# A change to a kernel

A Trainium2 kernel in raw Bass. Each change is traced through the code before it is run; then its result is given, and at the end why.

## The inputs

From the reference program:

~~~python
D_MODEL = 1024
BATCH = 1
SEQ = 512
DEPTH = 2
N_META = 16
NORM_EPS = 1e-6
SSM_D_INNER = 2 * D_MODEL
SSM_HEAD_DIM = 64
SSM_HEADS = SSM_D_INNER // SSM_HEAD_DIM
SSM_GROUPS = 4
SSM_HEADS_PER_GROUP = SSM_HEADS // SSM_GROUPS
SSM_STATE = 128
SSM_CONV = 4
SSM_CHUNK = 256
SSM_CONV_DIM = SSM_D_INNER + 2 * SSM_GROUPS * SSM_STATE
SSM_IN_DIM = SSM_D_INNER + SSM_CONV_DIM + SSM_HEADS
SB_HEAD_DIM = 64
SB_HEADS = D_MODEL // SB_HEAD_DIM
SB_WIDTH = SB_HEADS * SB_HEAD_DIM
SB_Q_BLOCK = 128
D_FF = 256 * ((8 * D_MODEL // 3 + 255) // 256)
FFN_CONV = 3
CHUNK = 64
LEFT_CHUNKS = 8
BAND = LEFT_CHUNKS + 1
ATTN_HEAD_DIM = 64
ATTN_HEADS = D_MODEL // ATTN_HEAD_DIM
MAX_REL = 256
DN_HEAD_DIM = 128
DN_HEADS = D_MODEL // DN_HEAD_DIM
DN_WIDTH = DN_HEADS * DN_HEAD_DIM
CONV_K = 4
D_FF_2 = 4 * D_MODEL
EPS = 1e-6
N_MIXERS = 2
N_ATTN_LAYERS = (DEPTH + 1) // 2
N_DN_LAYERS = DEPTH // 2
_drawn_inputs = setup_inputs
def setup_inputs(seed=0):
    out = dict(first_inputs(seed))
    for name, value in second_inputs(seed + 1).items():
        if name != "x":
            out[name + "_2"] = value
    return out
def setup_inputs(seed=0):
    import zlib
    import numpy as np
    out = dict(_drawn_inputs(seed))
    spreads = {}
    factors = {'kv_norm': 4.79,
     'sb_norm': 8.0,
     'ffn_norm': 2.884,
     'ffn_conv_b': 2.796,
     'attn_norm_2': 8.0,
     'attn_rel_bias_2': 4.111,
     'dn_norm_2': 3.619,
     'dn_head_norm_2': 6.276,
     'mlp_norm_2': 3.118,
     'final_norm_2': 2.872}
    for name, (base, spread) in spreads.items():
        noise = np.random.default_rng([zlib.crc32(name.encode()), seed]).standard_normal(out[name].shape)
        drawn = base * np.exp(spread * noise) if base else spread * noise
        out[name] = jnp.asarray(drawn.astype(out[name].dtype))
    for name, factor in factors.items():
        out[name] = (out[name] * factor).astype(out[name].dtype)
    return out
~~~

## The kernel

This version passes the check below. Parts that the changes do not touch are left out, as marked.

~~~python
from contextlib import ExitStack
import concourse.bass as bass
from concourse import mybir
F32 = mybir.dt.float32
F32R = mybir.dt.float32r
ACT = mybir.ActivationFunctionType
ALU = mybir.AluOpType
AX = mybir.AxisListType.X
P = 128
D = 1024
KT = D // P
META = 16
SEQ = 512
LA = META + SEQ
ROW = 576
# ... lines 16 to 55 left out
SLAB0, TILE0, TILES, KGS = {}, {}, {}, {}
# ... lines 57 to 67 left out
LBLK = [(128 * i, min(P, LA - 128 * i), LA - 128 * i) for i in range(5)]
LOFF = [0, 528, 928, 1200, 1344]
LT_IN = SEQ + 4
LPK = 1360
LBANK = [[(0, 0, 0, 256), (1, 0, 256, 272)], [(2, 0, 128, 400)], [(3, 0, 256, 272)],
         [(3, 272, 384, 144)], [(3, 416, 512, 16)]]
SBANK = [[(0, 0, 0, 416), (1, 400, 416, 112)], [(1, 0, 128, 400)], [(2, 0, 256, 272)],
         [(2, 272, 384, 144)], [(2, 416, 512, 16)]]
def build_program(nc, slabs, params, x_in, rel_in, consts_in, out):
    ctx = ExitStack()
    with ctx:
        sems = {}
        def S(name):
            if name not in sems:
                sems[name] = ctx.enter_context(nc.semaphore(name))
            return sems[name]
# ... lines 84 to 92 left out
        def sb(name, *shape, dt=F32, at=None):
            return place(name, [P, *shape], dt, at)[0]
# ... lines 95 to 100 left out
        A_SIZE = 2 * KT * ROW * 4
# ... lines 102 to 107 left out
        B, B0 = place("mix_b", [P, 5, D])
# ... lines 109 to 124 left out
        neg_tri = cst[:, 2 * P:3 * P]
# ... lines 126 to 128 left out
        pad, PAD_AT = place("conv_in", [P, 2, 3 + LA])
# ... lines 130 to 133 left out
        C_SIZE = nc.sbuf_usable_end - C0
        ps = ctx.enter_context(nc.psum_tensor("ps", [P, 8, 512], F32))
        def scratch(prefix, start, size):
            at = [start]
            def take(name, *shape, dt=F32):
                at[0] = (at[0] + 31) // 32 * 32
                n = 4
                for s in shape:
                    n *= s
                at[0] += n
                assert at[0] <= start + size, (prefix, name, at[0] - start - size)
                return sb(prefix + name, *shape, dt=dt, at=at[0] - n)
# ... lines 146 to 161 left out
            return S("tile_taken"), 2 + TILE0[NORM_AFTER[n]] + kt + 1
        def slab_hi(act, s, i=0):
            n = s + AHEAD
            act.wait_ge(S(f"w_loaded{n % RING}"), 16 * (n // RING + 1) + 16 * i)
            act.activation(w_high[:, n % RING, :], w_raw[:, n % RING, :], ACT.Copy).then_inc(S("w_hi"), 1)
        def slab_lo(dve, s, i=0):
            n = s + AHEAD
            dve.wait_ge(S("w_hi"), n + 1 + 4 * i)
            dve.tensor_tensor(w_low[:, n % RING, :], w_raw[:, n % RING, :],
                              w_high[:, n % RING, :].bitcast(F32), ALU.subtract).then_inc(S("w_lo"), 1)
# ... lines 172 to 192 left out
                    pe.wait_ge(S("tile_taken"), t0 + j // kgs + 1 + (4 // kgs) * i)
# ... lines 194 to 221 left out
        def blocks_pe(pe, s, bank, hi, lo, b0, b1, k0, start, stop, T=LA):
# ... lines 223 to 241 left out
                pe.wait_ge(S("tile_taken"), t0 + j + 1)
# ... lines 243 to 247 left out
                pe.wait_ge(S("tile_taken"), t0 + j + 1)
# ... lines 249 to 251 left out
        def take_scaled(dve, name, j, i, dst, T, scale=None):
# ... lines 253 to 258 left out
            op.then_inc(S("tile_taken"), 1)
# ... lines 260 to 262 left out
            dve.wait_ge(S("tile_taken"), taken(name, j, i))
# ... lines 264 to 293 left out
                                  ALU.add).then_inc(S("tile_taken"), 1)
# ... lines 295 to 461 left out
                                             rstd[:, 0:SEQ], ALU.max, ALU.mult).then_inc(S("tile_taken"), 1)
                    if j:
                        hid_lo(j - 1, i)
                    dve.wait_ge(S("tile_taken"), taken(name, j, i))
# ... lines 466 to 477 left out
                    act.wait_ge(S("tile_taken"), taken(name, j, i))
# ... lines 479 to 488 left out
        def softplus_dve(dve, sem, base, act_sem, act_val, x, bias, e, l, u, m, dst, first=1, last=9):
# ... lines 490 to 507 left out
        def scaled_stage_dve(dve, name, dst, T, scale=None):
# ... lines 509 to 529 left out
        def vtok_pe(pe, src, T, sem, base, first, bank=4):
# ... lines 531 to 540 left out
        def vtok_dve(dve, dst, T, first, bank=4):
# ... lines 542 to 547 left out
        take = scratch("ssd_", PAD_AT, nc.sbuf_usable_end - PAD_AT)
# ... lines 549 to 551 left out
        take = scratch("ssdc_", C0, C_SIZE)
# ... lines 553 to 557 left out
        take = scratch("ssda_", A0, A_SIZE)
# ... lines 559 to 561 left out
        take = scratch("ssdb_", B0 + 8 * LA * 4, 5 * D * 4 - 8 * LA * 4)
# ... lines 563 to 590 left out
        def packed(i, t):
            return LOFF[i] + t - LBLK[i][0]
# ... lines 593 to 608 left out
        def ssd_pe(pe):
# ... lines 610 to 614 left out
                pe.wait_ge(S("tile_taken"), Z_T + j + 1)
# ... lines 616 to 695 left out
            def out_tile(w):
                r, u = w // KT, w % KT
                if u == 0:
                    pe.wait_ge(S("hg_lo"), 4 * r + 4)
                if u % 2 == 0:
                    pe.wait_ge(S("w_lo"), OUT_S + w // 2 + 1)
                mm = blocks_pe(pe, OUT_S + w // 2, out_at(w), hg_hi, hg_lo, 4 * (u % 2), 4 * (u % 2) + 4, 4 * r, True, True)
                mm.then_inc(S("slab_done") if u % 2 else S("even_tile"), 1)
# ... lines 704 to 716 left out
            pe.wait_ge(S("tile_taken"), tiles_out("z"))
# ... lines 718 to 742 left out
                    slot_taken = (S("tile_taken"), 2 + OUT_T + hh - FIRST_OUT + 1)
# ... lines 744 to 756 left out
                    pe.wait_ge(S("tile_taken"), OUT_T + w + 1)
# ... lines 758 to 761 left out
        def ssd_act(act):
# ... lines 763 to 777 left out
                act.wait_ge(S("tile_taken"), taken("z", j, 0))
                act.activation(z_t[:, j, :], z_t[:, j, :], ACT.Silu).then_inc(S("z_silu"), 1)
            def factors():
# ... lines 781 to 784 left out
                act.activation(v, v, ACT.Exp).then_inc(S("ssd_split"), 1)
            def decay(hh):
# ... lines 787 to 789 left out
                for i in range(4):
                    op = act.activation(dec[:, hh % 4, P * i:P * i + P], ps[:, bc_bank(hh), P * i:P * i + P], ACT.Exp,
                                        bias=a_neg[:, i, hh:hh + 1])
# ... lines 793 to 798 left out
            def decay_into(p):
# ... lines 800 to 804 left out
                act.activation(into[:, p % 2, :], ps[:, E_BANK, 0:LA - P], ACT.Exp).then_inc(S("ssd_exp"), 1)
            def group_factor(g, b0):
# ... lines 807 to 813 left out
                act.activation(rstd[:], rstd[:], ACT.Exp, scale=-0.5).then_inc(S("ssd_grs"), 1)
            def group_hi(g, f):
                t = 4 * g + f
                act.wait_ge(S("hg_full"), t + 1)
                act.activation(hg_hi[:, t, :], X[:, t, :], ACT.Copy).then_inc(S("hg_hi"), 1)
            def take_prep(g, k):
# ... lines 820 to 830 left out
                act.activation(dst, src, ACT.Copy).then_inc(S("ssd_prep_taken"), 1)
# ... lines 832 to 839 left out
            for j in range(XT):
                if j:
                    slab_hi(act, Z0 + j)
                if j == 2:
                    act.preload_act_table_set("natural_log_exp_and_others")
                    softplus_act(act, sem, 0, dt_in[R2, :], col("ssd_dt_bias", 0, R2), row_e, row_l)
                    act.activation(nega[R2, :], col("ssd_a_log", 0, R2), ACT.Exp).then_inc(sem, 1)
                    for rows, k in ((R32, 0), (R_LO, SSM_HEADS), (R_NONE, 0)):
                        act.activation(pick_r[rows, :], ident[rows, k:k + SSM_HEADS], ACT.Copy)
                    act.activation(sel_r[:], ident, ACT.Copy).then_inc(S("ssd_split"), 1)
                if j == 7:
# ... lines 851 to 854 left out
                    act.activation(ln_rows, ln_rows, ACT.Ln).then_inc(S("ssd_split"), 1)
# ... lines 856 to 905 left out
        def ssd_dve(dve):
# ... lines 907 to 920 left out
            def decay_rows():
# ... lines 922 to 934 left out
                dve.tensor_scalar(later_r[:], causal, 1.0, BIG, ALU.subtract, ALU.mult).then_inc(S("ssd_split"), 1)
# ... lines 936 to 939 left out
                dve.tensor_tensor(last_rows, head.rearrange("p (h o) -> p h o", o=1).to_broadcast((SSM_HEADS, SSM_HEADS, META)),
                                  a_rows[R32, SEQ:LA].rearrange("p (o t) -> p o t", o=1)
                                  .to_broadcast((SSM_HEADS, SSM_HEADS, META)), ALU.mult).then_inc(S("ssd_scan"), 1)
# ... lines 943 to 947 left out
            def tokens():
                dve.wait_ge(S("ssd_rows_t"), 1)
                dve.tensor_copy(a_tok[:, 0:4, :].rearrange("p a b -> p (a b)"), ps[:, 7, 0:128])
                dve.tensor_copy(a_tok[0:META, 4, :], ps[0:META, 7, 128:160]).then_inc(S("ssd_tok"), 1)
# ... lines 952 to 963 left out
                dve.tensor_tensor(corner[0:META, :, :], corner[0:META, :, :],
                                  later_r[0:META, 0:META].bitcast(F32).rearrange("p (o t) -> p o t", o=1)
                                  .to_broadcast((META, SSM_HEADS, META)), ALU.add).then_inc(S("ssd_tok"), 1)
# ... lines 967 to 983 left out
            def weights(hh):
                g = hh // HPG
                dve.wait_ge(S("ssd_exp"), bc_no(hh))
                if hh % HPG == 0:
                    dve.wait_ge(S("ssd_prep_taken"), PREPS * g + CB + 1)
                d = dec[:, hh % 4, :]
                dve.tensor_tensor(d, d, cbm[:, g % 2, :], ALU.mult).then_inc(S("ssd_m"), 1)
# ... lines 991 to 1011 left out
            def group_lo(g, f):
                t = 4 * g + f
                dve.wait_ge(S("hg_hi"), t + 1)
                dve.tensor_tensor(hg_lo[:, t, :], X[:, t, :], hg_hi[:, t, :].bitcast(F32),
                                  ALU.subtract).then_inc(S("hg_lo"), 1)
            def add_out(w):
                if w % 2:
                    dve.wait_ge(S("slab_done"), OUT_S + w // 2 + 1)
                else:
                    dve.wait_ge(S("even_tile"), w // 2 + 1)
                b, u = out_at(w), w % KT
                dve.tensor_tensor(cut(h[:, u, :], LA), ps[:, b:b + 2, 0:264], cut(h[:, u, :], LA),
                                  ALU.add).then_inc(S("tile_taken"), 1)
# ... lines 1025 to 1090 left out
        def ssd_pool(pool):
# ... lines 1092 to 1117 left out
                        weigh(g + 1, c)
                for f in (1, 2, 3):
                    add_square(g, f)
# ... lines 1121 to 1129 stand in the diff
        SP_SPLIT = ((sp_hi1[:, LOFF[2] - LOFF[1]:LOFF[4] - LOFF[1]], LOFF[2], LOFF[4], 0),
                    (sp_hi1[:, 0:LOFF[2] - LOFF[1]], LOFF[1], LOFF[2], 1),
                    (sp_hi0[:, 416:LOFF[1]], 416, LOFF[1], 1),
                    (sp_hi0[:, 0:416], 0, 416, 2))
        run_t = {1: sb("sb_run1", LBLK[1][2], at=SQA_AT), 2: sb("sb_run2", LBLK[2][2], at=RVAR_AT),
                 3: sb("sb_run3", LBLK[3][2], at=RVAR_AT + 4 * LBLK[2][2])}
        q_swap = sb("sb_q_swap", LA - P, at=CST_AT + 4 * 12 * P)
        o_hi = sb("o_hi", KT, LA, dt=F32R, at=X0)
        o_lo = sb("o_lo", KT, LA, dt=F32R, at=X0 + KT * LA * 4)
        SB_PARTS = [((4, 3, 2), ((4, 2, 416, 512, 16), (3, 2, 272, 384, 144), (2, 2, 0, 256, 272)),
                     ((P, 2, 0, LOFF[2], 416), (META, 2, 416, LOFF[4], 16)),
                     ((P, LOFF[2], LOFF[4]), (META, LOFF[4], LPK))),
                    ((1,), ((1, 1, 0, 128, 400), (0, 1, 400, 416, 112)),
                     ((P, 1, 0, LOFF[1], 400), (P, 1, 400, 416, 112)), ((P, 416, LOFF[2]),)),
                    ((0,), ((0, 0, 0, 0, 416),), ((P, 0, 0, 0, 416),), ((P, 0, 416),))]
        NH = 16
        SV, TV0 = SLAB0["vq"], TILE0["vq"]
        def sb_base(hh):
            return 2 + 3 * (hh % 2)
        def k_swap(f):
            c = P * ((f + 4) % KT)
            return B[:, 0:2, c:c + P]
        def v_tile(f):
            return TV0 + 3 * f
        def q_tile(f):
            return TV0 + 3 * f + (1 if f < 2 else 2)
        def vt_tile(f):
            return TV0 + 3 * f + (2 if f < 2 else 1)
        def vt_bank(f):
# ... lines 1159 to 1164 stand in the diff
                s = SV + 2 * f
                if half == 0:
                    pe.wait_ge(S("w_lo"), s + 1)
                    if f == 0:
# ... lines 1169 to 1174 stand in the diff
            def q_half(f, half, bank):
                s = SV + 2 * f + 1
                if half == 0:
                    pe.wait_ge(S("w_lo"), s + 1)
                    if f == 0:
                        pe.wait_ge(S("tile_taken"), q_tile(0) + 1)
                    else:
                        pe.wait_ge(S("tile_taken"), 2 + q_tile(f))
                    pe.wait_ge(S("x_lo"), 32)
                mm = blocks_pe(pe, s, bank, mh, ml, 4 * half, 4 * half + 4, 4 * half, half == 0, half == 1)
                if half:
                    mm.then_inc(S("slab_done"), 1)
            def v_transposes(f):
                pe.wait_ge(S("tile_taken"), 2 + v_tile(f) + 1)
                for i, (s0, n, _) in enumerate(LBLK):
                    mm = pe.transpose(ps[0:n, vt_bank(f) + i // 4, P * (i % 4):P * (i % 4) + P], X[:, 15, s0:s0 + n], ident[:])
                mm.then_inc(S("sb_vt"), 1)
            def logits(hh):
# ... lines 1193 to 1199 stand in the diff
                def block(i, piece, start):
                    s0, n, _ = LBLK[i]
                    bk, c, t, m = SBANK[i][piece]
                    if i in (1, 2):
                        k, q = k_swap(f)[other, i - 1, :], q_swap[other, t - P:t - P + m]
                    else:
                        k, q = X[own, f, s0:s0 + n], X[own, 8 + f, t:t + m]
                    if i == 4 and f < KT - 1:
                        n, k = P, X[own, f:f + 2, :].rearrange("p a t -> p (a t)")[:, s0:s0 + P]
                    return pe.matmul(ps[0:n, b0 + bk, c:c + m], k, q, start=start, stop=True, skip_group_check=True)
# ... lines 1210 to 1217 left out
            def subtract_sums(hh):
                b0 = sb_base(hh)
                for k, (_, pieces, _, _) in enumerate(SB_PARTS):
                    pe.wait_ge(S("sb_masked"), 3 * hh + k + 1)
                    pe.wait_ge(S("sb_run"), 3 * hh + (2 if k == 0 else 3))
                    pe.wait_ge(S("sb_sp_lo"), 3 * hh + k + 1)
# ... lines 1224 to 1256 stand in the diff
                if u % 2 == 0:
                    pe.wait_ge(S("w_lo"), s + 1)
                pe.wait_ge(S("tile_taken"), t + (2 if all_taken else 1))
# ... lines 1260 to 1270 stand in the diff
                q_half(0, half, Q_BANK[0])
            v_transposes(0)
            for half in range(2):
                v_half(1, half, V_BANK[1])
            logits(0)
            for half in range(2):
                q_half(1, half, Q_BANK[1])
            logits(1)
# ... lines 1279 to 1294 stand in the diff
            stats_act(act, 2, LA)
            for j in range(KT):
                slab_hi(act, SLAB0["k"] + j)
                if j == 0:
                    act.wait_ge(S("slab_done"), SLAB0["k"])
                sem, v = after_residual(2, j)
                act.wait_ge(sem, v)
                act.activation(mh[:, j, :], h[:, j, :], ACT.Copy, scale=col("sb_norm", j)).then_inc(S("x_hi"), 1)
# ... lines 1303 to 1327 stand in the diff
                        op = act.activation(w[0:n, o:e], w[0:n, o:e], ACT.Exp)
                    op.then_inc(S("sb_exp"), 1)
            def softplus_hi(hh):
                if hh:
                    act.wait_ge(S("sb_sums"), 3 * hh)
                for k in range(3):
# ... lines 1334 to 1359 stand in the diff
                split_hi(act, 3, 4, u, "ffn_norm", LT_IN, KT)
                square(act, 3, u, LT_IN)
        def sb_dve(dve):
            stats_dve(dve, 2)
            for j in range(KT):
                slab_lo(dve, SLAB0["k"] + j)
                take_scaled(dve, "k", j, 0, X[:, j, :], LA)
                dve.wait_ge(S("x_hi"), KT * 3 + j + 1)
                dve.scalar_tensor_tensor(ml[:, j, :], h[:, j, :], col("sb_norm", j), mh[:, j, :].bitcast(F32),
                                         ALU.mult, ALU.subtract).then_inc(S("x_lo"), 1)
            def take_v(f, bank):
                dve.wait_ge(S("slab_done"), SV + 2 * f + 1)
                dve.tensor_tensor(cut(X[:, 15, :], LA), ps[:, bank:bank + 2, 0:264], cut(rstd[:], LA), ALU.mult)\
                   .then_inc(S("tile_taken"), 1)
            def take_q(f, bank):
                dve.wait_ge(S("slab_done"), SV + 2 * f + 2)
                dve.scalar_tensor_tensor(cut(X[:, 8 + f, :], LA), ps[:, bank:bank + 2, 0:264], 0.125, cut(rstd[:], LA),
                                         ALU.mult, ALU.mult).then_inc(S("tile_taken"), 1)
            def take_vt(f):
                b = vt_bank(f)
                dve.wait_ge(S("sb_vt"), f + 1)
# ... lines 1381 to 1389 stand in the diff
                        op = dve.scalar_tensor_tensor(s[0:n, o:o + m], ps[0:n, b0 + bk, c:c + m], 0.0, w[0:n, o:o + m],
# ... lines 1391 to 1397 stand in the diff
                        op = dve.tensor_scalar(w[0:n, o:o + m], ps[0:n, b0 + bk, c:c + m], 0.0, None, ALU.min)
                    op.then_inc(S("sb_min"), 1)
            def softplus_lo(hh):
                for k in range(3):
                    dve.wait_ge(S("sb_sp_hi"), 3 * hh + k + 1)
                    if k < 2:
# ... lines 1404 to 1417 stand in the diff
                if u % 2:
                    dve.wait_ge(S("slab_done"), s + 1)
                else:
                    dve.wait_ge(S("even_tile"), EVEN0["sb"] + 4 * r + u // 2 + 1)
# ... lines 1422 to 1428 stand in the diff
            take_v(0, V_BANK[0])
            slab_lo(dve, SV + 2)
            take_q(0, Q_BANK[0])
            dve.wait_ge(S("sb_zero"), 1)
            take_vt(0)
            slab_lo(dve, SV + 3)
            take_v(1, V_BANK[1])
            softplus_sum(0)
# ... lines 1437 to 1459 stand in the diff
                add_out(1, u, 2 * ((TILE0["sb_out1"] + u) % 2))
                if u >= 1:
# ... lines 1462 to 1476 stand in the diff
                for k, (blocks, _, _, _) in enumerate(SB_PARTS):
# ... lines 1478 to 1502 stand in the diff
            pe.matmul(ps[:, 4, :], ones[:, 0:P], sqa[:, 0:SEQ], start=True, stop=True)
            pe.wait_ge(S("join_sum"), KT - 1)
# ... lines 1505 to 1512 left out
        def join_act(act):
# ... lines 1514 to 1516 left out
            act.activation(v, v, ACT.Ln).then_inc(S("stat_ln"), 1)
            act.wait_ge(S("stat_ln"), 5)
            act.activation(rstd[:, 0:SEQ], v, ACT.Exp, scale=-0.5).then_inc(S("rstd_ready"), 1)
            act.wait_ge(S("rstd_ready"), 5)
            act.activation(v, ps[:, 4, :], ACT.Ln, scale=1.0 / D, bias=eps_col[:]).then_inc(S("join_ln"), 1)
            act.wait_ge(S("join_ln"), 1)
            act.activation(v, v, ACT.Exp, scale=-0.5).then_inc(S("join_rstd"), 1)
# ... lines 1524 to 1528 left out
        take = scratch("rel_", PAD_AT, nc.sbuf_usable_end - PAD_AT)
# ... lines 1530 to 1540 left out
        T_AT = [(3, 0), (4, 0), (5, 0), (4, 384)]
# ... lines 1542 to 1556 left out
        def rel_pe(pe):
# ... lines 1558 to 1561 left out
                    pe.wait_ge(S("tile_taken"), TR0 + n + (1 if n <= AHEAD_UNITS else 2))
# ... lines 1563 to 1565 left out
            def v_transposes(f):
                pe.wait_ge(S("tile_taken"), TR0 + 3 * f + 2 + 3)
                if f:
                    pe.wait_ge(S("rel_ta"), 2 * f)
                for i in range(4):
                    mm = pe.transpose(ps[:, 3, P * i:P * i + P], v_row[:, P * i:P * i + P], ident[:])
                mm.then_inc(S("rel_vt"), 1)
            def scores(hh):
                f, po = hh // 2, 64 * (hh % 2)
                if hh % 2 == 0:
                    pe.wait_ge(S("tile_taken"), TR0 + 3 * f + 2 + 2)
# ... lines 1577 to 1579 left out
                own, other = slice(po, po + 64), slice(64 - po, P - po)
# ... lines 1581 to 1592 left out
            def transposes(hh):
# ... lines 1594 to 1598 left out
                for j in range(4):
                    bk, c = T_AT[j]
# ... lines 1601 to 1604 left out
            def values(p):
                if p:
                    pe.wait_ge(S("rel_o"), p)
                else:
                    pe.wait_ge(S("tile_taken"), TR0 + AHEAD_UNITS + 2)
                pe.wait_ge(S("rel_ta"), 2 * p + 2)
                pe.wait_ge(S("rel_tb"), 2 * p + 2)
                for j in range(4):
                    n = SEQ - P * j
                    for z in range(2):
                        hh = 2 * p + z
                        mm = pe.matmul(ps[64 * z:64 * z + 64, O_BANK, P * j:SEQ], B[:, j, 64 * hh:64 * hh + 64],
                                       probT[:, z, TOFF[j]:TOFF[j] + n], start=j == 0, stop=j == 3, skip_group_check=True)
                mm.then_inc(S("rel_values"), 1)
            def out_tile(r, u):
                s, t = SLAB0[f"rel_out{r}"] + u // 2, TILE0[f"rel_out{r}"] + u
                if u % 2 == 0:
                    pe.wait_ge(S("w_lo"), s + 1)
                if r == 0 and u == 5:
                    pe.wait_ge(S("rel_biased"), 4 * NH)
                pe.wait_ge(S("tile_taken"), t + (2 if r == 0 and u < 5 else 1))
                mm = blocks_pe(pe, s, out_bank(r, u), mh, ml, 4 * (u % 2), 4 * (u % 2) + 4, 4 * r, True, True, SEQ)
                mm.then_inc(S("slab_done") if u % 2 else S("even_tile"), 1)
            pe.wait_ge(S("w_lo"), SR + 1)
            pe.wait_ge(S("tile_taken"), TR0 + 2)
# ... lines 1630 to 1659 left out
            pe.wait_ge(S("rel_o"), NH // 2)
            for u in range(KT):
                out_tile(1, u)
        def rel_act(act):
# ... lines 1664 to 1667 left out
            def exps(hh):
                act.wait_ge(S("rel_max"), hh + 1)
                for i in range(4):
                    v = prob[:, hh % 2, POFF[i]:POFF[i] + P * (i + 1)]
                    act.activation(v, v, ACT.Exp,
                                   bias=rmax[:, hh % 2, i:i + 1], accum_out=rsum[:, hh % 2, i:i + 1]).then_inc(S("rel_exp"), 1)
            def take_t(hh):
# ... lines 1675 to 1677 left out
                act.activation(probT[:, hh % 2, 0:512], ps[:, 3, :], ACT.Copy).then_inc(S("rel_ta"), 1)
            def out_hi(p):
                act.wait_ge(S("rel_values"), p + 1)
                act.activation(mh[:, p, 0:SEQ], ps[:, O_BANK, :], ACT.Copy).then_inc(S("rel_o_hi"), 1)
# ... lines 1682 to 1699 left out
        def rel_dve(dve):
# ... lines 1701 to 1714 left out
                op.then_inc(S("tile_taken"), 1)
            def take_vt(f):
                dve.wait_ge(S("rel_vt"), f + 1)
                dve.tensor_copy(B[:, 0:4, P * f:P * f + P], ps[:, 3, :].rearrange("p (a n) -> p a n", a=4))\
                   .then_inc(S("rel_vt_taken"), 1)
# ... lines 1720 to 1751 left out
            def out_lo(p):
                dve.wait_ge(S("rel_o_hi"), p + 1)
                dve.tensor_tensor(ml[:, p, 0:SEQ], ps[:, O_BANK, :], mh[:, p, 0:SEQ].bitcast(F32),
                                  ALU.subtract).then_inc(S("rel_o"), 1)
            def add_out(r, u):
                bank = out_bank(r, u)
                if u % 2:
                    dve.wait_ge(S("slab_done"), SLAB0[f"rel_out{r}"] + u // 2 + 1)
                else:
                    dve.wait_ge(S("even_tile"), EVEN0["rel"] + 4 * r + u // 2 + 1)
                dve.wait_ge(S("x2_done"), u + 1)
                dve.tensor_tensor(hv(u, SEQ), ps[:, bank, :], hv(u, SEQ), ALU.add).then_inc(S("tile_taken"), 1)
# ... lines 1764 to 1816 left out
        take = scratch("dn_", A0, A_SIZE)
# ... lines 1818 to 1857 left out
        DN_TOP, DN_LOW = slice(0, HALF_P), slice(HALF_P, P)
# ... lines 1859 to 1861 left out
        def dn_packed(t, q, rows=slice(0, P)):
            return t[rows, DN_CP * q:DN_CP * q + DN_CP, 0:HALF_P]
        def dn_packed_bank(bank, q, rows=slice(0, P)):
# ... lines 1865 to 1910 left out
            pe.wait_ge(S("tile_taken"), tiles_out("dn_z"))
# ... lines 1912 to 2027 left out
        def dn_act(act):
# ... lines 2029 to 2040 left out
            def l2_factors(g):
                for u in range(4 * g, 4 * g + 4):
                    act.wait_ge(S("l2_sum"), u + 1)
                    act.activation(l2_buf[u % NL2], ps[:, 4 + u % 4, :], ACT.Ln, bias=eps_col[:]).then_inc(S("l2_ln"), 1)
# ... lines 2045 to 2065 left out
                    act.wait_ge(S("tile_taken"), taken("dn_z", j, 0))
# ... lines 2067 to 2078 left out
            def out_factors(pr):
                for z in range(2):
                    act.wait_ge(S("dn_osum"), 2 * pr + z + 1)
                    act.activation(osq[z][:, 0:SEQ], ps[:, 4 * z + 1, :], ACT.Ln, scale=1.0 / P,
                                   bias=eps_col[:]).then_inc(S("dn_oln"), 1)
# ... lines 2084 to 2086 left out
            def out_hi(pr):
                for z in range(2):
                    hh = 2 * pr + z
                    act.wait_ge(S("dn_ofull"), 2 * hh + 2)
                    act.activation(mh[:, hh, 0:SEQ], zd_t[:, hh, 0:SEQ], ACT.Copy).then_inc(S("dn_o_hi"), 1)
            for pr in range(DH // 2):
                both = [(z, 2 * pr + z, 4 * z, buf[z]) for z in range(2)]
                for z, hh, b0, w in both:
                    act.wait_ge(S("dn_bc"), hh + 1)
                    for c in range(CH):
                        op = act.activation(w[DM][:, c, :], ps[:, b0, P * c:P * c + P], ACT.Relu, scale=-1.0,
                                            bias=gc_tok[:, c, hh:hh + 1])
# ... lines 2099 to 2101 left out
                for z, hh, b0, w in both:
# ... lines 2103 to 2105 left out
                    for c in range(CH):
                        act.activation(kfac[z][:, c:c + 1], gc_tok[:, c, hh:hh + 1], ACT.Exp, scale=-1.0,
                                       bias=glast[z][:, c:c + 1])
# ... lines 2109 to 2113 left out
                for k in range(1, 7):
                    for z, hh, b0, w in both:
                        if k == 1:
                            act.wait_ge(S("dn_pm"), hh + 1)
                        rows = DN_LOW if k == 6 else slice(0, P)
# ... lines 2119 to 2123 left out
                    if k in (2, 3):
                        for c in range(CH):
                            op = act.activation(buf[z][BV][:, c, :], B[:, c, P * (2 * pr + z):P * (2 * pr + z) + P], ACT.Copy,
                                                scale=be_tok[:, c, 2 * pr + z:2 * pr + z + 1])
                        op.then_inc(S("dn_bv"), 1)
                    elif k in (4, 5):
# ... lines 2130 to 2133 left out
                        for c in range(CH):
                            op = act.activation(buf[z][KD][:, c, :], k_tok[:, c, P * (2 * pr + z):P * (2 * pr + z) + P], ACT.Copy,
                                                scale=kfac[z][:, c:c + 1])
# ... lines 2137 to 2214 left out
            def out_lo(pr):
                for z in range(2):
                    hh = 2 * pr + z
                    dve.wait_ge(S("dn_o_hi"), hh + 1)
                    dve.tensor_tensor(ml[:, hh, 0:SEQ], zd_t[:, hh, 0:SEQ], mh[:, hh, 0:SEQ].bitcast(F32),
                                      ALU.subtract).then_inc(S("dn_o"), 1)
# ... lines 2221 to 2366 left out
        nothing = lambda e: None
# ... lines 2368 to 2400 left out
                sp.wait_ge(S("tile_taken"), 2 + q_tile(f) + 1)
# ... lines 2402 to 2406 left out
                sp.wait_ge(S("tile_taken"), 2 + TR0 + 3 * f + 2)
# ... lines 2408 to 2453 left out
            dve.sem_inc(S("tile_taken"), 2)
# ... lines 2455 to 2489 left out
        at = 0
# ... lines 2491 to 2514 left out
    values = {
        "ssd_norm": tiles_of(a["ssd_norm"][0]), "ssd_conv_w": tiles_of(conv), "ssd_conv_b": tiles_of(conv_b),
        "ssd_dt_bias": column(np, np.tile(a["ssd_dt_bias"][0], 2)), "ssd_a_log": column(np, np.tile(a["ssd_a_log"][0], 2)),
        "ssd_d_skip": tiles_of(np.repeat(a["ssd_d_skip"][0], SSM_IN // SSM_HEADS)),
        "ssd_gate_norm": tiles_of(a["ssd_gate_norm"][0]), "kv_norm": tiles_of(a["kv_norm"]),
        "sb_norm": tiles_of(a["sb_norm"][0]), "ffn_norm": tiles_of(a["ffn_norm"].reshape(-1)),
# ... lines 2521 to 2555 left out
~~~

## The check

Each version is built for the chip and then run in the instruction-level simulator with its race detector on. The run must end, and the outputs must be finite and agree with the reference within bounds. A version can fail by a data race, a semaphore race, a deadlock, NaN or inf, wrong values, a read of memory that it has not written, or a refusal by the build. The simulator fills memory that was never written with NaN and refuses most reads of bytes that still belong to an earlier tile. The race detector takes semaphore waits and drains, with what follows from them, as order. Queue order serves between TensorE's matmuls and transposes, except in the row-tile case below; on another engine it does not order a compute instruction's write after an earlier compute instruction's read, whatever the distance. It also counts as data races, when nothing orders them, two engines on one PSUM bank and 32-partition quadrant, reads included; two matmuls from different row tiles of one tiling mode into one bank and quadrant; and two Pool instructions in which different Q7 cores both read or both write the same 16 partitions, the cores being counted from each operand's start partition. A wait on an engine's compute instruction covers its earlier compute instructions. Most reads of SBUF or PSUM bytes last written under another tensor's name are refused, padding included.

## Change 1, to the kernel above

~~~diff
--- before.py
+++ after.py
@@ -1121,9 +1121,9 @@
             pool.wait_ge(S("ssd_gsum"), GROUPS)
             stats_pool(pool, 1, LA)
         take = scratch("sb_", PAD_AT, nc.sbuf_usable_end - PAD_AT)
-        sp_t = take("softplus", 2, LPK)
-        sw_t = take("weights", 2, LPK)
-        sp_lo = sb("sb_softplus_lo", 2, LPK, dt=F32R, at=PAD_AT)
+        sp_t = take("softplus", 3, LPK)
+        log_t = take("log", LPK)
+        sp_lo = sb("sb_softplus_lo", 3, LPK, dt=F32R, at=PAD_AT)
         sp_hi0 = sb("sb_softplus_hi0", LBLK[0][2], dt=F32R, at=SQB_AT)
         sp_hi1 = sb("sb_softplus_hi1", LOFF[4] - LOFF[1], dt=F32R, at=CST_AT + 4 * 4 * P)
         tri_r = sb("sb_tri", P, dt=F32R, at=SQA_AT + 4 * LBLK[1][2])
@@ -1159,6 +1159,9 @@
             return 0 if f else 4
         V_BANK, Q_BANK = (2, 6), (0, 0)
         O_PIECES = ((0, 0, 0, 256), (1, 0, 256, 272))
+        OUT0_BANK = (0, 0, 0, 0, 2, 0, 2, 0)
+        def o_bank(p):
+            return 0 if p < KT - 1 else 5
         def sb_pe(pe):
             gemm(pe, "k", xh, xl, LA, ready=(S("x_lo"), 16), norm=2)
             def v_half(f, half, bank):
@@ -1169,6 +1172,8 @@
                         pe.wait_ge(S("tile_taken"), v_tile(0) + 1)
                     elif f > 1:
                         pe.wait_ge(S("tile_taken"), 2 + v_tile(f))
+                        if f > 2:
+                            pe.wait_ge(S("sb_o"), f - 2)
                 mm = blocks_pe(pe, s, bank, xh, xl, 4 * half, 4 * half + 4, 4 * half, half == 0, half == 1)
                 if half:
                     mm.then_inc(S("slab_done"), 1)
@@ -1193,7 +1198,7 @@
                 f, po, b0 = hh // 2, 64 * (hh % 2), sb_base(hh)
                 pe.wait_ge(S("tile_taken"), 2 + (vt_tile(0) if hh == 0 else v_tile(1) if hh == 1 else q_tile(f)) + 1)
                 if hh >= 2:
-                    pe.wait_ge(S("sb_o"), hh - 1)
+                    pe.wait_ge(S("sb_min"), 3 * (hh - 2) + 3)
                 if hh % 2 == 0:
                     pe.wait_ge(S("swapped"), 64 * (f + 1))
                 own, other = slice(po, po + 64), slice(64 - po, P - po)
@@ -1224,33 +1229,40 @@
                     for i, bk, c, t, m in pieces:
                         p = packed(i, t)
                         if i == 4:
-                            mm = pe.matmul(ps[:, b0 + bk, c:c + m], neg_tri, sp_t[:, hh % 2, p:p + m],
+                            mm = pe.matmul(ps[:, b0 + bk, c:c + m], neg_tri, sp_t[:, hh % 3, p:p + m],
                                            start=False, stop=True, skip_group_check=True)
                         else:
                             high = sp_hi1[:, p - LOFF[1]:p - LOFF[1] + m] if i else sp_hi0[:, p:p + m]
-                            for v in (high, sp_lo[:, hh % 2, p:p + m]):
+                            for v in (high, sp_lo[:, hh % 3, p:p + m]):
                                 mm = pe.matmul(ps[:, b0 + bk, c:c + m], tri_r[:], v,
                                                start=False, stop=True, skip_group_check=True)
                         if i < 4:
                             sj = LBLK[i + 1][0]
                             a = max(t, sj)
-                            later = run_t[i + 1][:, a - sj:t + m - sj] if i < 3 else sp_t[:, hh % 2, packed(4, a):LPK]
+                            later = run_t[i + 1][:, a - sj:t + m - sj] if i < 3 else sp_t[:, hh % 3, packed(4, a):LPK]
                             mm = pe.matmul(ps[:, b0 + bk, c + a - t:c + m], neg_ones, later,
                                            start=False, stop=True, skip_group_check=True)
                     mm.then_inc(S("sb_sums"), 1)
-            def values(hh):
-                po, b0 = 64 * (hh % 2), sb_base(hh)
-                pe.wait_ge(S("sb_min"), 3 * hh + 3)
+            def values(p):
+                if p < 6:
+                    pe.wait_ge(S("tile_taken"), 2 + q_tile(p + 2) + 1)
+                elif p == 6:
+                    pe.wait_ge(S("tile_taken"), 2 + TILE0["sb_out0"] + 3)
+                else:
+                    pe.wait_ge(S("sb_min"), 3 * 15 + 3)
                 for k, (blocks, _, _, _) in enumerate(SB_PARTS):
-                    pe.wait_ge(S("sb_w"), 3 * hh + k + 1)
+                    pe.wait_ge(S("sb_w"), 3 * (2 * p + 1) + k + 1)
                     for i in blocks:
                         s0 = LBLK[i][0]
                         for bk, c, l0, m in O_PIECES:
                             t = max(l0, s0)
                             if t < l0 + m:
-                                mm = pe.matmul(ps[po:po + 64, b0 + bk, c + t - l0:c + m], B[:, i, 64 * hh:64 * hh + 64],
-                                               sw_t[:, hh % 2, packed(i, t):packed(i, t) + l0 + m - t],
-                                               start=(bk, i) in ((1, 4), (0, 1)), stop=i == 0, skip_group_check=True)
+                                for z in range(2):
+                                    hh = 2 * p + z
+                                    mm = pe.matmul(ps[64 * z:64 * z + 64, o_bank(p) + bk, c + t - l0:c + m],
+                                                   B[:, i, 64 * hh:64 * hh + 64],
+                                                   sp_t[:, hh % 3, packed(i, t):packed(i, t) + l0 + m - t],
+                                                   start=(bk, i) in ((1, 4), (0, 1)), stop=i == 0, skip_group_check=True)
                 mm.then_inc(S("sb_values"), 1)
             def out_tile(r, u, bank, all_taken):
                 s, t = SLAB0[f"sb_out{r}"] + u // 2, TILE0[f"sb_out{r}"] + u
@@ -1260,11 +1272,14 @@
                 mm = blocks_pe(pe, s, bank, o_hi[:, :, LA - LT_IN:LA], o_lo[:, :, LA - LT_IN:LA], 4 * (u % 2), 4 * (u % 2) + 4,
                                4 * r, True, True, LT_IN)
                 mm.then_inc(S("slab_done") if u % 2 else S("even_tile"), 1)
-            def filler(hh, half):
-                if hh < 12:
-                    (q_half if hh % 2 else v_half)(hh // 2 + 2, half, 0)
-                else:
-                    out_tile(0, 2 * (hh - 12) + half, 0, True)
+            def out_early(u):
+                if u == 0:
+                    pe.wait_ge(S("sb_o"), 6)
+                elif u == 3:
+                    pe.wait_ge(S("sb_o"), 7)
+                elif u == 4:
+                    pe.wait_ge(S("sb_min"), 3 * 14 + 3)
+                out_tile(0, u, OUT0_BANK[u], u < 4)
             for half in range(2):
                 v_half(0, half, V_BANK[0])
             for half in range(2):
@@ -1279,16 +1294,34 @@
             pe.wait_ge(S("tile_taken"), 2 + q_tile(1) + 1)
             v_transposes(1)
             pe.wait_ge(S("sb_tri"), 1)
-            for hh in range(NH):
-                subtract_sums(hh)
-                filler(hh, 0)
-                values(hh)
-                filler(hh, 1)
-                if hh + 2 < NH:
-                    logits(hh + 2)
-                if hh < 12 and hh % 2 == 0:
-                    v_transposes(hh // 2 + 2)
-            pe.wait_ge(S("sb_o"), NH)
+            for p in range(6):
+                subtract_sums(2 * p)
+                for half in range(2):
+                    v_half(p + 2, half, 0)
+                logits(2 * p + 2)
+                v_transposes(p + 2)
+                subtract_sums(2 * p + 1)
+                for half in range(2):
+                    q_half(p + 2, half, 0)
+                logits(2 * p + 3)
+                values(p)
+            subtract_sums(12)
+            out_early(0)
+            logits(14)
+            out_early(1)
+            subtract_sums(13)
+            out_early(2)
+            logits(15)
+            values(6)
+            subtract_sums(14)
+            out_early(3)
+            out_early(4)
+            subtract_sums(15)
+            out_early(5)
+            out_early(6)
+            values(7)
+            out_early(7)
+            pe.wait_ge(S("sb_o"), KT)
             for u in range(KT):
                 out_tile(1, u, 2 * ((TILE0["sb_out1"] + u) % 2), u == 0)
         def sb_act(act):
@@ -1303,25 +1336,28 @@
             for j in range(4):
                 slab_hi(act, SV + j)
             act.preload_act_table_set("natural_log_exp_and_others")
-            def softplus_parts(hh):
-                b0, w = sb_base(hh), sw_t[:, hh % 2, :]
+            def softplus_parts(hh, between=None):
+                b0 = sb_base(hh)
                 act.wait_ge(S("sb_logits"), 2 * hh + 2)
-                if hh >= 2:
-                    act.wait_ge(S("sb_values"), hh - 1)
+                if hh:
+                    act.wait_ge(S("sb_softplus"), 3 * hh)
                 for _, _, spans, _ in SB_PARTS:
                     for n, bk, c, o, m in spans:
-                        op = act.activation(w[0:n, o:o + m], ps[0:n, b0 + bk, c:c + m], ACT.Abs)
+                        op = act.activation(log_t[0:n, o:o + m], ps[0:n, b0 + bk, c:c + m], ACT.Abs)
                 op.then_inc(S("sb_abs"), 1)
                 act.wait_ge(S("sb_abs"), hh + 1)
-                act.activation(w[:, 0:LOFF[4]], w[:, 0:LOFF[4]], ACT.Exp, scale=-1.0)
-                act.activation(w[0:META, LOFF[4]:LPK], w[0:META, LOFF[4]:LPK], ACT.Exp, scale=-1.0).then_inc(S("sb_e"), 1)
+                act.activation(log_t[:, 0:LOFF[4]], log_t[:, 0:LOFF[4]], ACT.Exp, scale=-1.0)
+                act.activation(log_t[0:META, LOFF[4]:LPK], log_t[0:META, LOFF[4]:LPK], ACT.Exp, scale=-1.0)\
+                   .then_inc(S("sb_e"), 1)
+                if between is not None:
+                    out_hi(between)
                 act.wait_ge(S("sb_e"), hh + 1)
                 for _, _, _, parts in SB_PARTS:
                     for n, o, e in parts:
-                        op = act.activation(w[0:n, o:e], w[0:n, o:e], ACT.Ln, bias=1.0)
+                        op = act.activation(log_t[0:n, o:e], log_t[0:n, o:e], ACT.Ln, bias=1.0)
                     op.then_inc(S("sb_ln"), 1)
             def weights(hh):
-                w = sw_t[:, hh % 2, :]
+                w = sp_t[:, hh % 3, :]
                 for k, (_, _, _, parts) in enumerate(SB_PARTS):
                     act.wait_ge(S("sb_min"), 3 * hh + k + 1)
                     for n, o, e in parts:
@@ -1334,26 +1370,31 @@
                     act.wait_ge(S("sb_masked"), 3 * hh + k + 1)
                     for high, o, e, part in SP_SPLIT:
                         if part == k:
-                            op = act.activation(high, sp_t[:, hh % 2, o:e], ACT.Copy)
+                            op = act.activation(high, sp_t[:, hh % 3, o:e], ACT.Copy)
                     op.then_inc(S("sb_sp_hi"), 1)
-            def out_hi(hh):
-                po, b0 = 64 * (hh % 2), sb_base(hh)
-                act.wait_ge(S("sb_values"), hh + 1)
+            def out_hi(p):
+                act.wait_ge(S("sb_values"), p + 1)
                 for bk, c, l0, m in O_PIECES:
-                    op = act.activation(o_hi[po:po + 64, hh // 2, l0:l0 + m], ps[po:po + 64, b0 + bk, c:c + m], ACT.Copy)
+                    op = act.activation(o_hi[:, p, l0:l0 + m], ps[:, o_bank(p) + bk, c:c + m], ACT.Copy)
                 op.then_inc(S("sb_o_hi"), 1)
             act.activation(tri_r[:], neg_tri, ACT.Copy).then_inc(S("sb_tri"), 1)
             act.wait_ge(S("sb_zero"), 1)
             softplus_parts(0)
             softplus_hi(0)
-            for hh in range(NH):
-                if hh + 1 < NH:
-                    softplus_parts(hh + 1)
-                weights(hh)
-                slab_hi(act, SV + 4 + hh)
-                out_hi(hh)
-                if hh + 1 < NH:
-                    softplus_hi(hh + 1)
+            softplus_parts(1)
+            for p in range(KT):
+                slab_hi(act, SV + 4 + 2 * p)
+                softplus_hi(2 * p + 1)
+                weights(2 * p)
+                if p + 1 < KT:
+                    softplus_parts(2 * p + 2)
+                weights(2 * p + 1)
+                slab_hi(act, SV + 5 + 2 * p)
+                if p + 1 < KT:
+                    softplus_hi(2 * p + 2)
+                    softplus_parts(2 * p + 3, p)
+                else:
+                    out_hi(p)
             for u in range(KT):
                 if u % 2 == 0:
                     slab_hi(act, SLAB0["sb_out1"] + u // 2)
@@ -1381,9 +1422,9 @@
                 dve.tensor_copy(B[:, 0:4, P * f:P * f + P], ps[:, b, :].rearrange("p (a n) -> p a n", a=4))
                 dve.tensor_copy(B[0:META, 4, P * f:P * f + P], ps[0:META, b + 1, 0:P]).then_inc(S("tile_taken"), 1)
             def softplus_sum(hh):
-                b0, w, s = sb_base(hh), sw_t[:, hh % 2, :], sp_t[:, hh % 2, :]
-                if hh >= 2:
-                    dve.wait_ge(S("sb_sums"), 3 * (hh - 1))
+                b0, w, s = sb_base(hh), log_t, sp_t[:, hh % 3, :]
+                if hh >= 3:
+                    dve.wait_ge(S("sb_values"), (hh - 3) // 2 + 1)
                 for k, (_, _, spans, _) in enumerate(SB_PARTS):
                     dve.wait_ge(S("sb_ln"), 3 * hh + k + 1)
                     for n, bk, c, o, m in spans:
@@ -1391,7 +1432,7 @@
                                                       ALU.max, ALU.add)
                     op.then_inc(S("sb_softplus"), 1)
             def log_weights(hh):
-                b0, w = sb_base(hh), sw_t[:, hh % 2, :]
+                b0, w = sb_base(hh), sp_t[:, hh % 3, :]
                 for k, (_, _, spans, _) in enumerate(SB_PARTS):
                     dve.wait_ge(S("sb_sums"), 3 * hh + k + 1)
                     for n, bk, c, o, m in spans:
@@ -1404,14 +1445,13 @@
                         dve.wait_ge(S("sb_run"), 3 * hh + 2 + k)
                     for high, o, e, part in SP_SPLIT:
                         if part == k:
-                            op = dve.tensor_tensor(sp_lo[:, hh % 2, o:e], sp_t[:, hh % 2, o:e], high.bitcast(F32), ALU.subtract)
+                            op = dve.tensor_tensor(sp_lo[:, hh % 3, o:e], sp_t[:, hh % 3, o:e], high.bitcast(F32), ALU.subtract)
                     op.then_inc(S("sb_sp_lo"), 1)
-            def out_lo(hh):
-                po, b0 = 64 * (hh % 2), sb_base(hh)
-                dve.wait_ge(S("sb_o_hi"), hh + 1)
+            def out_lo(p):
+                dve.wait_ge(S("sb_o_hi"), p + 1)
                 for bk, c, l0, m in O_PIECES:
-                    op = dve.tensor_tensor(o_lo[po:po + 64, hh // 2, l0:l0 + m], ps[po:po + 64, b0 + bk, c:c + m],
-                                           o_hi[po:po + 64, hh // 2, l0:l0 + m].bitcast(F32), ALU.subtract)
+                    op = dve.tensor_tensor(o_lo[:, p, l0:l0 + m], ps[:, o_bank(p) + bk, c:c + m],
+                                           o_hi[:, p, l0:l0 + m].bitcast(F32), ALU.subtract)
                 op.then_inc(S("sb_o"), 1)
             def add_out(r, u, bank):
                 s, t = SLAB0[f"sb_out{r}"] + u // 2, TILE0[f"sb_out{r}"] + u
@@ -1422,7 +1462,7 @@
                 dve.tensor_tensor(cut(hv(u, LT_IN), LT_IN), ps[:, bank:bank + 2, 0:LT_IN // 2], cut(hv(u, LT_IN), LT_IN),
                                   ALU.add).then_inc(S("tile_taken"), 1)
             slab_lo(dve, SV)
-            for rows in (sp_t[:, :, LOFF[4]:LPK], sw_t[:, :, LOFF[4]:LPK], B[:, 4, :]):
+            for rows in (sp_t[:, :, LOFF[4]:LPK], B[:, 4, :]):
                 op = dve.memset(rows, 0.0)
             op.then_inc(S("sb_zero"), 1)
             slab_lo(dve, SV + 1)
@@ -1437,23 +1477,30 @@
             take_q(1, Q_BANK[1])
             softplus_lo(0)
             take_vt(1)
-            for hh in range(NH):
-                log_weights(hh)
-                if hh + 1 < NH:
-                    softplus_sum(hh + 1)
-                slab_lo(dve, SV + 4 + hh)
-                if hh >= 12:
-                    add_out(0, 2 * (hh - 12), 0)
-                out_lo(hh)
-                if hh + 1 < NH:
-                    softplus_lo(hh + 1)
-                if hh >= 12:
-                    add_out(0, 2 * (hh - 12) + 1, 0)
-                elif hh % 2:
-                    take_q(hh // 2 + 2, 0)
+            for p in range(KT):
+                log_weights(2 * p)
+                softplus_sum(2 * p + 1)
+                slab_lo(dve, SV + 4 + 2 * p)
+                softplus_lo(2 * p + 1)
+                if p < 6:
+                    take_v(p + 2, 0)
+                    take_vt(p + 2)
                 else:
-                    take_v(hh // 2 + 2, 0)
-                    take_vt(hh // 2 + 2)
+                    for u in ((0, 1), (3, 4))[p - 6]:
+                        add_out(0, u, OUT0_BANK[u])
+                log_weights(2 * p + 1)
+                if p + 1 < KT:
+                    softplus_sum(2 * p + 2)
+                slab_lo(dve, SV + 5 + 2 * p)
+                if p < 6:
+                    take_q(p + 2, 0)
+                else:
+                    for u in ((2,), (5, 6))[p - 6]:
+                        add_out(0, u, OUT0_BANK[u])
+                if p + 1 < KT:
+                    softplus_lo(2 * p + 2)
+                out_lo(p)
+            add_out(0, 7, OUT0_BANK[7])
             for u in range(KT):
                 if u % 2 == 0:
                     slab_lo(dve, SLAB0["sb_out1"] + u // 2)
@@ -1462,15 +1509,15 @@
                     split_lo(dve, 4, u - 1, "ffn_norm", LT_IN, KT)
             split_lo(dve, 4, KT - 1, "ffn_norm", LT_IN, KT)
         def sb_pool(pool):
-            def keep_earlier(t, hh, ready, sem):
+            def keep_earlier(hh):
                 for k, (blocks, _, _, _) in enumerate(SB_PARTS):
-                    pool.wait_ge(ready, 3 * hh + k + 1)
+                    pool.wait_ge(S("sb_exp"), 3 * hh + k + 1)
                     for i in blocks:
                         n = LBLK[i][1]
-                        v = t[0:n, hh % 2, LOFF[i]:LOFF[i] + n]
+                        v = sp_t[0:n, hh % 3, LOFF[i]:LOFF[i] + n]
                         op = pool.affine_select(out=v, in_=v, compare_op=ALU.is_gt, fill=0.0, base=0,
                                                 pattern=[[1, n]], channel_multiplier=-1)
-                    op.then_inc(sem, 1)
+                    op.then_inc(S("sb_w"), 1)
             def running_sums(hh):
                 if hh:
                     pool.wait_ge(S("sb_sums"), 3 * hh)
@@ -1478,25 +1525,27 @@
                     pool.wait_ge(S("sb_softplus"), 3 * hh + k + 1)
                     for i in blocks:
                         n, nl = LBLK[i][1:]
-                        v = sp_t[0:n, hh % 2, LOFF[i]:LOFF[i] + n]
+                        v = sp_t[0:n, hh % 3, LOFF[i]:LOFF[i] + n]
                         op = pool.affine_select(out=v, in_=v, compare_op=ALU.is_gt, fill=0.0, base=0,
                                                 pattern=[[1, n]], channel_multiplier=-1)
                     op.then_inc(S("sb_masked"), 1)
                     for i in blocks:
                         if i in run_t:
                             n, nl = LBLK[i][1:]
-                            own, sums = sp_t[:, hh % 2, LOFF[i]:LOFF[i] + nl], run_t[i]
-                            earlier = sp_t[:, hh % 2, LOFF[4]:LPK] if i == 3 else run_t[i + 1][:]
+                            own, sums = sp_t[:, hh % 3, LOFF[i]:LOFF[i] + nl], run_t[i]
+                            earlier = sp_t[:, hh % 3, LOFF[4]:LPK] if i == 3 else run_t[i + 1][:]
                             pool.wait_ge(S("sb_masked"), 3 * hh + k + 1)
                             if i < 3:
                                 pool.wait_ge(S("sb_run"), 3 * hh + 3 - i)
                             pool.tensor_copy(sums[:, 0:P], own[:, 0:P])
                             pool.tensor_tensor(sums[:, P:nl], own[:, P:nl], earlier, ALU.add).then_inc(S("sb_run"), 1)
             running_sums(0)
-            for hh in range(NH):
-                keep_earlier(sw_t, hh, S("sb_exp"), S("sb_w"))
-                if hh + 1 < NH:
-                    running_sums(hh + 1)
+            for p in range(KT):
+                running_sums(2 * p + 1)
+                keep_earlier(2 * p)
+                keep_earlier(2 * p + 1)
+                if p + 1 < KT:
+                    running_sums(2 * p + 2)
             stats_pool(pool, 3, LT_IN)
         def join_pe(pe):
             pe.wait_ge(S("sumsq"), 7 * 5)
~~~

### Trace

1. Inventory, in diff order.
 - Scratch: `sp_t` grows to 3 slots, `sw_t` becomes one `log_t`, and `sp_lo` becomes 3 slots at PAD_AT.
 - New `OUT0_BANK` and `o_bank`. `v_half` gains an `sb_o` wait.
 - `logits` waits on `sb_min` instead of `sb_o`. `subtract_sums` uses `hh % 3`.
 - `values(p)` handles two heads and writes banks 0/1, or 5/6 for p=7.
 - `filler` becomes `out_early`. The PE, ACT, DVE and Pool loops become pair loops.
 - `sb_values`, `sb_o_hi` and `sb_o` now count to 8.
 - `keep_earlier` acts on `sp_t`.

2. Space. Old scratch is (2+2)·1360·4 = 21760 bytes. New is (3+1)·1360·4 = 21760, each take a multiple of 32. `sp_lo` covers the three `sp_t` slots exactly, so the take limit is unchanged.

3. Names and unwritten bytes.
 - `sp_lo` writes columns 0..1344 of a slot. Could a later read under `sp_t` hit them?
 - `log_weights` writes 928..1344, 1344..1360 (16 rows), 528..928, 416..528 and 0..416 under `sp_t` before Exp, `affine_select` and `values` read.
 - Head hh+3 starts with `softplus_sum`, again a full write under `sp_t`.
 - Rows 16..127 of columns 1344..1360 are read by the K=128 matmuls. `memset` on `sp_t[:, :, LOFF[4]:LPK]` zeroes them in all three slots, and nothing overwrites them.
 - `log_t` is read in its tail only on rows 0..15, which Abs wrote. Closed.

4. In-place reuse of a slot as weights. `log_weights` part 0 waits `sb_sums` 3hh+1.
 - PE took `sb_run` 3hh+2 and `sb_sp_lo` 3hh+1 first, so Pool's reads of blocks 2, 3, 4 and the hi/lo splits are over.
 - Part 1 has `sb_run` 3hh+3 behind it, which covers Pool's read of block 1.
 - Part 2 rewrites 0..416, whose only PE reads are in part 2; block 0 has no running sum.

5. Slot reuse. `softplus_sum(hh)` waits `sb_values` (hh-3)//2+1. hh=3 waits 1 (pair 0 holds head 0), hh=4 waits 1 (head 1), hh=5 waits 2 (head 2), hh=15 waits 7 (head 12, pair 6). Every case names the pair holding head hh-3.

6. Single `log_t`. Abs of head hh waits `sb_softplus` 3hh, the last DVE read for hh-1. Exp waits `sb_abs` and Ln waits `sb_e`. The `out_hi` between them touches other bytes.

7. Logit banks. Head hh uses 2..4 or 5..7. `logits(hh)` needs head hh-2's readers finished: Abs, `softplus_sum`, then `log_weights`. `sb_min` 3(hh-2)+3 is the last of these. `values` no longer writes there except p=7, which waits `sb_min` 48, head 15's end.

8. Banks 0/1 in the pair loop.
 - `values(p)` waits for `q_tile(p+2)` taken. The next writer, `v_half(p+3)`, waits `sb_o` p+1, issued by `out_lo(p)`.
 - For f=2 the earlier user is vt1, covered by `2 + v_tile(2)`.
 - After `values(5)`, `out_early(0)` waits `sb_o` 6. u=1 and u=2 wait all earlier tiles. `values(6)` waits three out tiles taken. u=3 waits `sb_o` 7.
 - u=4 uses banks 2/3 after `sb_min` 45. With base T+2, u=5 waits tiles 0..3, u=6 tiles 0..4 (bank 2's u=4), u=7 tiles 0..5.
 - The first `out_tile(1, 0)` waits all tiles; later ones alternate 0 and 2. No overlap appears.

9. Accumulation bits in `values`. Starts are (bank 1, i=4) and (bank 0, i=1), once per z. By the Trainium skill's PSUM page, `first_mm` clears the bank over the written quadrants only; z=0 writes quadrants 0-1 and z=1 quadrants 2-3, so the halves do not clear each other. In bank 1, i=4 sets columns 256..272, i=3 adds there and overwrites 128..256, and i=2 extends to 0. K is 128 for both, so there are no distinct row tiles.

10. Pair readiness. `values(p)` waits only `sb_w` 3(2p+1)+k+1. Pool increments all three for 2p before any for 2p+1, so both heads are covered.

11. Aliases. `o_hi[:, p]` lies on X tile p and `o_lo[:, p]` on X tile 8+p. `logits` of f reads k tiles f and f+1, and both heads of p precede `values(p)` on PE, hence `out_hi(p)`. X tile 15 is overwritten only by `out_lo(7)`. `k_swap(f)` for f≥4 overwrites B block f-4; the shown sp wait is `q_tile(f)` taken, and `values(f-3)` precedes `q_half(f)` on PE. `take_vt(p+2)` overwrites a swap consumed pairs earlier. The other swap lines are left out.

12. Deadlock, first pair.
 - PE `subtract_sums(0)` needs `softplus_lo(0)`, in the DVE prologue. ACT `softplus_parts(1)` needs `sb_softplus` 3 and `logits(1)`, both issued.
 - DVE: `log_weights(0)`, `softplus_sum(1)`, `softplus_lo(1)`. ACT supplies `softplus_hi(1)` after sums(0); Pool supplies `running_sums(1)`.
 - PE `v_half(2)`, `logits(2)` (needs `sb_min` 3), `v_transposes(2)` after `take_v(2)`, then sums(1).
 - ACT `weights(0)`, `softplus_parts(2)`, `weights(1)` follow. `take_q(2)` frees bank 0, `values(0)` runs, `out_hi(0)` inside `softplus_parts(3)`, then `out_lo(0)`.

13. Middle pair, p=3. `v_half(5)` waits `sb_o` 3, from `out_lo(2)`. That needs `out_hi(2)` inside `softplus_parts(7)`, which needs `logits(7)` and sum(6), both in pair 2. `softplus_sum(7)` waits `sb_values` 3 and Ln(7), available. No cycle.

14. Tail.
 - p=6: `add_out` 0,1 precede `log_weights(13)`; PE runs u=0, `logits(14)`, u=1, sums(13). u=2 is added after `softplus_sum(14)`, whose logits are issued; then `logits(15)` and `values(6)`.
 - p=7: `softplus_sum(15)` needs `sb_values` 7 and Ln(15), past `out_hi(6)`; both exist. `add_out` 3,4 match PE's u=3,4 before sums(15). `add_out` 5,6 match the order before `values(7)`; `out_lo(7)` then `add_out(0, 7)` close it. Tile order stays 0..7.

15. Weight slabs. RING and AHEAD are in left-out lines. Taking AHEAD one below RING as the tight case, `slab_hi(SV+4+2p)` needs slab SV+3+2p finished, which was `q_half(p+1)`. `slab_hi(SV+5+2p)` needs SV+4+2p, finished before sums(2p+1), which `weights(2p+1)` depends on. In the tail SV+16, SV+17 and SV+18 finish with u=1, 3, 5, each ahead of its demand. The other end, AHEAD 1, also finds `w_lo` ready.

16. Weighing. No fault was met. The riskiest access is `softplus_sum` overwriting a three-slot buffer that also holds the weights, closed by `dve.wait_ge(S("sb_values"), (hh - 3) // 2 + 1)`. The residue is the unseen sp swap and load lines, which may depend on changed counts. The forecast is a pass.

Verdict before the run: it passes the check (chance of passing: 83 in 100).

### Result

The version passed the check.

## Why change 1 passed

A near version failed with a data race:

~~~text
PsumBankConflict: PSUM bank conflict (core 0): PE WRITE(ps) and the earlier DVE READ(ps) both use PSUM bank 6, partitions 0-31, and nothing orders them: the earlier instruction is DVE instruction #1033 and engine PE is only synchronized with DVE instructions through #1031.
Prior Instruction I-7573 : DVE TensorScalarPtr out=[dt.float32@sb_softplus_98_set+416:[[4080, 128], [1, 112]]] in=[dt.float32@ps_set+3472:[[4096, 128], [1, 112]], 0] op0=AluOpType.min reverse0=False op1=AluOpType.bypass reverse1=False apply_transpose=False is_tensor_scalar_addr=False is_scalar_tensor_tensor=False is_tensor_tensor_scan=False negate_second_output=False  update:S[sb_min]++1
[cut]
~~~

From that version to this one:

~~~diff
--- before.py
+++ after.py
@@ -1249,4 +1249,6 @@
                 elif p == 6:
                     pe.wait_ge(S("tile_taken"), 2 + TILE0["sb_out0"] + 3)
+                else:
+                    pe.wait_ge(S("sb_min"), 3 * 15 + 3)
                 for k, (blocks, _, _, _) in enumerate(SB_PARTS):
                     pe.wait_ge(S("sb_w"), 3 * (2 * p + 1) + k + 1)
~~~

The easiest place to break is `values(7)`. `o_bank(7)` returns 5, so its output goes to banks 5 and 6, inside the 5 to 7 that `sb_base(15)` gives head 15's logits. `log_weights(15)` still reads them part by part.

Its `sb_w` wait for k = 0 is 46. Through Pool's `sb_exp` wait and ACT's `sb_min` wait, that reaches only part 0 of `log_weights(15)`. Blocks 4, 3 and 2 then write bank 6 (`bk` = 1), while part 1 of `log_weights(15)` reads bank 6.

The added `pe.wait_ge(S("sb_min"), 3 * 15 + 3)` waits for 48, the end of all three parts, before the first matmul. Pairs 0 to 6 write banks 0 and 1, which no logits use.

The near version lacks that line. Its message names a DVE `min` with ps offset 3472 = 6·512 + 400, 112 wide, into `sp_t` column 416. That is part 1's second span. PE was ordered only through #1031, and the reader is #1033, which fits part 0's last instruction and part 1's two.

The deciding rule is in the check and message: two engines on one bank and quadrant must be ordered. The PSUM page states the same hazard for trn2. The chip was not run.

The trace in hindsight. The forecast was right. Step 7 decided it: "except p=7, which waits `sb_min` 48" is the line whose absence broke the near version, though step 16 ranked the `softplus_sum` overwrite as riskiest.

Step 11 is false in "X tile 15 is overwritten only by `out_lo(7)`". `take_v` writes `X[:, 15, :]` for every f, and `take_q(7)` writes `X[:, 8 + f, :]`, also tile 15. That is safe because `take_vt(7)`, which waits `sb_vt` 8, precedes `take_q(7)` on DVE.

Step 15 assumed values for RING and AHEAD, and step 11 assumed the layout of X and the left-out swap lines. The simulator pass shows no fault there in that run.

To carry over. When an accumulator moves into banks that another engine still reads in parts, check that the wait before its first matmul covers the last part's read of those banks, not only the part that feeds that matmul.
